# A change to a kernel

A Trainium2 kernel in raw Bass. Each change is traced through the code before it is run; then its result is given, and at the end why.

## The inputs

From the reference program:

~~~python
D_MODEL = 1024
BATCH = 1
SEQ = 1024
DEPTH = 1
DEC_BATCH = 8
DEC_SEQ = 8
PAST_LEN = 256
PAGE_SIZE = 128
BRANCH_W = D_MODEL // 2
GLA_H = 4
GLA_DK = BRANCH_W // (2 * GLA_H)
GLA_DV = BRANCH_W // GLA_H
GLA_LR = 16
GLA_TAU = 16.0
GLA_CHUNK = 64
FOX_HD = 64
FOX_H = BRANCH_W // FOX_HD
FOX_QBLK = 128
CONV_D = BRANCH_W
CONV_W = 3
N_BRANCH = 3
N_EXPERTS = 16
N_GROUPS = 4
EXP_PER_GROUP = N_EXPERTS // N_GROUPS
TOP_K = 2
D_EXPERT = D_MODEL // 4
LN_EPS = 1e-5
DEEPNORM_ALPHA = (2 * DEPTH) ** 0.25
DEEPNORM_BETA = (8 * DEPTH) ** -0.25
IN_SPLITS = (
    ('gla_q', GLA_H * GLA_DK), ('gla_k', GLA_H * GLA_DK), ('gla_v', GLA_H * GLA_DV),
    ('gla_a', GLA_LR), ('gla_r', GLA_H * GLA_DV),
    ('fox_q', FOX_H * FOX_HD), ('fox_k', FOX_H * FOX_HD), ('fox_v', FOX_H * FOX_HD),
    ('fox_f', FOX_H),
    ('conv_b', CONV_D), ('conv_c', CONV_D), ('conv_h', CONV_D),
    ('gate', N_BRANCH * D_MODEL),
)
D_IN = sum(n for _, n in IN_SPLITS)
~~~

The reference program's inputs, by name, type and shape:

~~~text
x_prompt: float32 [1, 1024, 1024]
x_sample: float32 [8, 8, 1024]
cache_fox_k: float32 [1, 20, 128, 8, 64]
cache_fox_v: float32 [1, 20, 128, 8, 64]
cache_fox_logf: float32 [1, 20, 128, 8]
state_gla: float32 [1, 8, 4, 64, 128]
state_conv: float32 [1, 8, 2, 512]
page_table: int32 [8, 2]
w_in: float32 [1, 1024, 7704]
w_gla_a2: float32 [1, 16, 256]
b_gla_a: float32 [1, 256]
gla_norm_g: float32 [1, 512]
b_fox_f: float32 [1, 8]
conv_w: float32 [1, 3, 512]
w_branch: float32 [1, 3, 512, 1024]
w_out: float32 [1, 1024, 1024]
ln1_g: float32 [1, 1024]
ln1_b: float32 [1, 1024]
w_router: float32 [1024, 16]
b_router: float32 [16]
w_e_gate: float32 [1, 16, 1024, 256]
w_e_up: float32 [1, 16, 1024, 256]
w_e_down: float32 [1, 16, 256, 1024]
ln2_g: float32 [1, 1024]
ln2_b: float32 [1, 1024]
~~~

## The kernel

This version passes the check below. Parts that the changes do not touch are left out, as marked.

~~~python
from contextlib import ExitStack
import concourse.bass as bass
import numpy as np
from concourse import mybir
F32 = mybir.dt.float32
F32R = mybir.dt.float32r
I32 = mybir.dt.int32
U32 = mybir.dt.uint32
BF16 = mybir.dt.bfloat16
ALU = mybir.AluOpType
ACT = mybir.ActivationFunctionType
X = mybir.AxisListType.X
D = 1024
KC = D // 128
SEQ = 1024
DB, DT = 8, 8
TOK = SEQ + DB * DT
BW = 512
H_GLA, DK, DV = 4, 64, 128
LR = 16
H_FOX, HD = 8, 64
CHUNK = 64
PAGE = 128
NPAGE = 2
# ... lines 25 to 28 left out
NT = 9
# ... lines 30 to 35 left out
    def __init__(self, eng, sem, start=0):
        self.eng, self.sem, self.n = eng, sem, start
# ... lines 38 to 44 left out
    last = [n for n in nums if n + 1 not in nums]
# ... lines 46 to 56 left out
SLAB = 3 * KC * 128
def weight_views(sh, blocks, chunks):
    two = [part[:, :].rearrange("p (r b k n) -> p r b k n", r=2, b=blocks, k=chunks) for part in (sh.slab_hi, sh.slab_lo)]
    return sh.slab_raw[:, :].rearrange("p (b k n) -> p b k n", b=blocks, k=chunks), two[0], two[1]
# ... lines 61 to 69 left out
def stage_front(nc, sh):
    NCH = SEQ // CHUNK
    RW, RH, RO = 2, 4, 4
    W1, WH = KC * 128, RH * KC * 128
# ... lines 74 to 112 left out
    with ExitStack() as ctx:
        def sb(name, shape, dt=F32):
            return ctx.enter_context(nc.sbuf_tensor("fr_" + name, shape, dt))
        def sem(name):
            return sh.sem("fr_" + name)
# ... lines 118 to 124 stand in the diff
        rest = [wide[:, 4 * NT * DV + TOK * i:4 * NT * DV + TOK * i + TOK] for i in range(5)]
        rs, q, kin, kend = rest[0:2], rest[2], rest[3], rest[4]
        kez_s = kend[0:64, 0:DB * 128].rearrange("p (b n) -> p b n", b=DB)
        T = sb("T", [128, 3, TOK])
# ... lines 129 to 135 stand in the diff
        c_run, c_neg = z, a
        u_s = u[:, SEQ + 2:TOK + 18].rearrange("p (b s) -> p b s", b=DB)
        y_s = y[:, SEQ:TOK].rearrange("p (b s) -> p b s", b=DB)
        qz = sb("qz", [128, 9 * 64])
        kT = sb("kT", [128, 2, 128])
        att, att_s = sb("att", [128, 2, 2, 128]), sb("att_s", [64, 2, 64])
        mask, mask_s = sb("mask", [128, 128], I32), sb("mask_s", [64, 64], I32)
        decay, row_b = sb("decay", [128, NCH + DB]), sb("row_b", [64, DB])
        b_end = sb("b_end", [128, NCH + DB])
# ... lines 145 to 150 left out
        (const, pool_s, cleared, x_tr, x_head, x_tail, w_head, w_tail, unit_mm, s_out, b2_mm, b2_free,
         c_in, act_s, dve_s, sp_ready, lf_ready, c_ready, lf_out, z_ready, b_ready, e12, e3, e4,
         k_ready, q_ready, att_mm, att_ready, kt_out, ds_mm, s_ready, o_mm, o_out, dss_mm, s0_new, kes_ready,
         sg_ready, ss_ready, root_ready, on_ready, oh_ready, ol_ready, st_ready) = (sem(n) for n in (
# ... lines 155 to 157 left out
             "kt_out", "ds_mm", "s_ready", "o_mm", "o_out", "dss_mm", "s0_new", "kes_ready", "sg_ready",
             "ss_ready", "root_ready", "on_ready", "oh_ready", "ol_ready", "st_ready"))
        c_st, sm_st, state_in, gla_st, state_st = (sh.dma_sem("fr_" + n) for n in ("c_st", "sm_st", "state_in", "gla_st", "state_st"))
        o_st = [sh.dma_sem(f"fr_o_st{i}") for i in range(RO)]
        x_in, w_in = ([sem(f"{n}{i}") for i in range(m)] for n, m in (("x_in", NT), ("w_in", RW)))
# ... lines 163 to 165 left out
        sh.front = Shared()
        sh.front.x_in = x_in
        sh.front.units, sh.front.chunks, sh.front.bank2 = (unit_mm, len(units)), (ol_ready, len(chunk)), (b2_free, len(bank2))
        sh.front.unit_free = [(unit_free[i], len(range(i, len(units), 2))) for i in range(2)]
        sh.front.o_st = [(o_st[r], 32 * (len(chunk) // RO)) for r in range(RO)]
        sh.front.gla_st, sh.front.c_st, sh.front.s0_new, sh.front.o_out = (gla_st, 16 * 8), (c_st, 32), (s0_new, 8), (o_out, 2 * NT)
# ... lines 172 to 174 left out
                return sh.ps[0:128 if g < 8 else 64, n % 2, 0:256]
            return sh.ps[:, n % 2, 0:GROUPS[g][1]]
        def freed(eng, kind, i, g):
            n = first_unit[kind, i] + g
# ... lines 179 to 184 stand in the diff
            ch(eng.memset(sh.ident[:, :], 0.0))
            ch(eng.affine_select(out=sh.ident[:, :], in_=sh.ident[:, :], compare_op=ALU.not_equal,
                                 fill=1.0, base=0, pattern=[[-1, 128]], channel_multiplier=1))
            eng.memset(w_raw[:, 0], 0.0).then_inc(cleared, 1)
# ... lines 189 to 211 left out
            for buf in (att[:, :, :, :], att_s[:, :, :], qz[:, :], ss[:, :], S[:, :, :]):
# ... lines 213 to 224 left out
            eng.dma_start(sh.c_dram[1], c_neg).then_inc(c_st, 16)
            eng.wait_ge(lf_out, 1)
            eng.dma_start(sh.prompt_fox_logf[0, 0].rearrange("(t p) h -> p t h", p=128), lf_tm[:, 0:8, :]).then_inc(sm_st, 16)
# ... lines 228 to 247 stand in the diff
                        store_conv(2 * p + 1, i - 3)
            eng.wait_ge(b2_free, bank2["st", 3, 0] + 1)
            eng.dma_start(sh.prompt_conv[0, 0], st_tm[0:2, :]).then_inc(state_st, 16)
            eng.dma_start(sh.sample_conv[0].rearrange("b j c -> (b j) c"), st_tm[2:NS, :]).then_inc(state_st, 16)
            eng.wait_ge(state_st, 32)
            eng.wait_ge(gla_st, 16 * 8)
# ... lines 254 to 256 left out
        def _(eng):
# ... lines 258 to 262 left out
            def load_block(n):
                if n >= RW:
                    eng.wait_ge(w_tail, n - RW + 1)
                eng.dma_start(w_raw[:, n % RW], sh.w_in[0, :, blocks[n]:blocks[n] + 128].rearrange("(k p) n -> p k n", p=128)
                              ).then_inc(w_in[n % RW], 16)
# ... lines 268 to 270 left out
            for col, at, n in ((FF, 0, H_FOX), (GA, 32, LR)):
                eng.dma_start(w_raw[:, 0, :, at:at + n], sh.w_in[0, :, col:col + n].rearrange("(k p) n -> p k n", p=128)
# ... lines 273 to 287 left out
        def _(eng):
            def work(n, k0, k1):
# ... lines 290 to 301 left out
                elif kind == "v":
                    b, m = place_of(block_of[kind, i]), 128 if g < 8 else 64
                    for k in range(k0, k1):
                        for j, (x, w) in enumerate(((sh.xh, w_hi), (sh.xl, w_hi), (sh.xh, w_lo))):
                            mm = eng.matmul(out, x[:, k, 128 * g:128 * g + m], w[:, b:b + 2, k, :],
                                            start=(k == 0 and j == 0), stop=(k == KC - 1 and j == 2), skip_group_check=True)
                else:
                    b, (t0, tn) = place_of(block_of[kind, i]), GROUPS[g]
                    for k in range(k0, k1):
                        for j, (w, x) in enumerate(((w_hi, sh.xh), (w_hi, sh.xl), (w_lo, sh.xh))):
                            mm = eng.matmul(out, w[:, b, k, :], x[:, k, t0:t0 + tn],
                                            start=(k == 0 and j == 0), stop=(k == KC - 1 and j == 2), skip_group_check=True)
# ... lines 314 to 353 left out
            def transpose_out(p, i):
# ... lines 355 to 358 left out
                    n = 128 if t < 8 else 64
                    mm = eng.transpose(sh.ps[:, 2, 128 * (t % 4):128 * (t % 4) + n], v[0:n, p, t, 128 * h:128 * h + 128],
                                       sh.ident[0:n, 0:n])
# ... lines 362 to 374 stand in the diff
                if t >= 1:
# ... lines 376 to 406 stand in the diff
                    eng.wait_ge(kes_ready, p + 1)
                    eng.wait_ge(s_ready, s_count(p, NCH))
# ... lines 409 to 416 stand in the diff
                for t in ts:
                    transpose_x(t)
                eng.wait_ge(x_tail, 6 * (g + 1))
# ... lines 420 to 429 left out
            for p in range(2):
# ... lines 431 to 445 left out
                for b2 in range(4):
                    new_sample_state(p, b2)
                    fill(p, 3 * NT + b2)
# ... lines 449 to 464 left out
        def _(eng):
            def head(n):
# ... lines 467 to 472 left out
                eng.wait_ge(w_in[n % RW], 16 * (n // RW + 1) + (16 if n % RW == 0 else 0))
                eng.activation(w_hi[:, place_of(n)], w_raw[:, n % RW], ACT.Copy).then_inc(w_head, 1)
            def x_heads(e0, e1):
                for e in range(e0, e1):
# ... lines 477 to 479 left out
                    eng.activation(sh.xh[:, 4 * half:4 * half + 4, 128 * t:128 * t + n],
                                   sh.ps[:, 2 + e % 6, :].rearrange("p (k n) -> p k n", k=4)[:, :, 0:n],
                                   ACT.Copy).then_inc(x_head, 1)
            def place(n):
# ... lines 484 to 488 left out
                if kind == "s":
                    if g == 0:
                        eng.wait_ge(c_in, 96)
                    eng.activation(gaT[:, t0:t0 + tn], bank[32:48, :], ACT.Copy).then_inc(s_out, 1)
# ... lines 493 to 500 left out
                elif kind == "v":
                    eng.activation(v[0:128 if g < 8 else 64, i, g, :], bank, ACT.Copy).then_inc(free, 1)
# ... lines 503 to 507 left out
                elif kind == "c":
# ... lines 509 to 511 left out
                    eng.activation(c_sb[i][:, t0:t0 + tn], bank, ACT.Copy).then_inc(free, 1)
# ... lines 513 to 518 left out
            def out_head(c, src):
                if c >= RO:
                    eng.wait_ge(o_st[c % RO], 32 * (c // RO))
                eng.activation(oh[:, c % RO, 0:src.shape[1]], src, ACT.Copy).then_inc(oh_ready, 1)
            def serve(p, slot):
                for n in finished(p, slot):
                    place(n)
            def copy_state(c):
                eng.wait_ge(b2_mm, bank2["st", c, 0] + 1)
                eng.activation(st_tm[:, 128 * c:128 * c + 128], sh.ps[0:NS, 2, 0:128], ACT.Copy).then_inc(b2_free, 1)
# ... lines 529 to 540 stand in the diff
                out_head(chunk["o", p, i], rs[i // 3][:, t0:t0 + tn])
            def first(kind, i):
                return first_unit[kind, i]
            ch = Chain(eng, act_s)
            def magnitude(p):
                if p == 1:
                    eng.wait_ge(gla_st, 64)
# ... lines 548 to 590 left out
            for p in range(2):
# ... lines 592 to 597 left out
                for b2 in range(4):
                    serve(p, 3 * NT + b2)
# ... lines 600 to 627 left out
        def _(eng):
            ch = Chain(eng, dve_s)
            def tail(n):
# ... lines 631 to 635 left out
                eng.tensor_tensor(w_lo[:, place_of(n)], w_raw[:, n % RW], f32(w_hi[:, place_of(n)]), ALU.subtract).then_inc(w_tail, 1)
            def x_tails(e0, e1):
                for e in range(e0, e1):
                    t, half = divmod(e, 2)
                    n = 128 if t < 8 else 64
                    at = (slice(None), slice(4 * half, 4 * half + 4), slice(128 * t, 128 * t + n))
                    eng.wait_ge(x_head, e + 1)
                    eng.tensor_tensor(sh.xl[at], sh.ps[:, 2 + e % 6, :].rearrange("p (k n) -> p k n", k=4)[:, :, 0:n],
                                      f32(sh.xh[at]), ALU.subtract).then_inc(x_tail, 1)
            def place(n, between=None):
# ... lines 646 to 649 left out
                    eng.wait_ge(unit_mm, n + 1)
                if kind == "k":
                    eng.wait_ge(e12, 2 * i + 2)
                    eng.wait_ge(e4, i + 1)
                    if i == 0 and g == 0:
                        eng.wait_ge(c_st, 32)
                    if i == 1 and g == 0:
                        eng.wait_ge(o_mm, NT)
                        eng.wait_ge(dss_mm, 4)
                    eng.tensor_tensor(kin[:, t0:t0 + tn], bank, T[:, 2, t0:t0 + tn], ALU.mult)
                    eng.tensor_tensor(kend[:, t0:t0 + tn], bank, T[:, 0, t0:t0 + tn], ALU.mult).then_inc(free, 1)
                    if g == 2:
                        for m in range(3):
                            freed(eng, "k", i, m)
                        eng.sem_inc(k_ready, 1)
                elif kind == "q":
                    eng.scalar_tensor_tensor(out=q[:, t0:t0 + tn], in0=bank, scalar=DK ** -0.5, in1=T[:, 1, t0:t0 + tn],
                                             op0=ALU.mult, op1=ALU.mult).then_inc(free, 1)
                    if g == 2:
# ... lines 669 to 672 left out
                        else:
                            eng.wait_ge(gla_st, 32)
                            ch(eng.memset(S[:, 0, :], 0.0))
                        eng.sem_inc(s_ready, 1)
                        eng.tensor_copy(qz[:, :].rearrange("p (b s) -> p b s", s=72)[:, :, 0:DT],
# ... lines 678 to 704 left out
            def convolve(c, between):
# ... lines 706 to 710 left out
                for j in (1, 2):
                    eng.scalar_tensor_tensor(out=y[:, 0:SEQ], in0=u[:, j:j + SEQ], scalar=tap[j], in1=y[:, 0:SEQ],
                                             op0=ALU.mult, op1=ALU.add)
                    ch(eng.scalar_tensor_tensor(out=y_s, in0=u_s[:, :, j:j + DT], scalar=tap[j], in1=y_s,
                                                op0=ALU.mult, op1=ALU.add))
# ... lines 716 to 729 left out
            def log_decay(p):
# ... lines 731 to 733 left out
                eng.tensor_tensor_scan(T[:, 0, :], again[:, :], T[:, 2, :], 0.0, ALU.mult, ALU.add).then_inc(b_ready, 1)
            def to_chunk_end(p):
                eng.wait_ge(e12, 2 * p + 2)
                ch(eng.tensor_copy(decay[:, 0:NCH], T[:, 1, CHUNK - 1:SEQ:CHUNK]))
                ch(eng.tensor_copy(decay[:, NCH:], T[:, 1, SEQ + DT - 1:TOK:DT]))
                ch(eng.tensor_copy(b_end[:, 0:NCH], T[:, 0, CHUNK - 1:SEQ:CHUNK]))
                ch(eng.tensor_copy(b_end[:, NCH:], T[:, 0, SEQ + DT - 1:TOK:DT]))
                bp = T[:, 0, 0:SEQ].rearrange("p (c s) -> p c s", s=CHUNK)
                bs = T[:, 0, SEQ:TOK].rearrange("p (c s) -> p c s", s=DT)
                ch(eng.tensor_tensor(bp, bp, b_end[:, 0:NCH].unsqueeze(2).broadcast_to([128, NCH, CHUNK]), ALU.subtract))
                eng.tensor_tensor(bs, bs, b_end[:, NCH:].unsqueeze(2).broadcast_to([128, DB, DT]),
                                  ALU.subtract).then_inc(e3, 1)
            def small_sums():
# ... lines 747 to 749 left out
                ch(eng.tensor_tensor_scan(c_run[:, 0:SEQ], again[0:H_FOX, 1:2].broadcast_to([H_FOX, SEQ]), logf[:, 0:SEQ], 0.0,
                                          ALU.mult, ALU.add))
                eng.tensor_tensor_scan(c_run[:, SEQ:TOK], again[0:H_FOX, SEQ:TOK], logf[:, SEQ:TOK], 0.0, ALU.mult,
                                       ALU.add).then_inc(c_ready, 1)
# ... lines 754 to 761 left out
            def place_k(p, t):
                n = 128 if t < 8 else 64
                eng.wait_ge(b2_mm, bank2["k", p, t] + 1)
                if t < 8:
# ... lines 766 to 769 left out
                    eng.tensor_copy(kT[:, t % 2, :], sh.ps[:, 2, 0:128]).then_inc(b2_free, 1)
                    eng.wait_ge(b2_free, bank2["k", p, t] + 1)
                    eng.sem_inc(kt_out, 1)
                else:
                    for b in range(DB):
                        last = eng.tensor_scalar(kez_s[:, b, :], sh.ps[0:64, 2, 0:128], row_b[:, b:b + 1], None, ALU.mult)
# ... lines 776 to 778 left out
                    eng.sem_inc(kt_out, 1)
            def mask_scores(p, t):
                i = NT * p + t
                eng.wait_ge(att_mm, i + 1)
                if t < 8:
                    if t >= 2:
                        eng.wait_ge(o_mm, i - 1)
                    eng.copy_predicated(att[:, t % 2, :, :], mask[:, :].unsqueeze(1).broadcast_to([128, 2, 128]), sh.ps[:, 3:5, 0:128]).then_inc(att_ready, 1)
                else:
                    eng.copy_predicated(att_s[:, :, :], mask_s[:, :].unsqueeze(1).broadcast_to([64, 2, 64]), sh.ps[0:64, 3:5, 0:64]).then_inc(att_ready, 1)
            def carry(p, t):
                i = NT * p + t
                eng.wait_ge(ds_mm, 8 * p + t + 1)
                for c in range(2):
                    m = 2 * t + c
                    eng.wait_ge(s_ready, s_count(p, m))
                    if m >= 3 and c == 1:
# ... lines 796 to 805 stand in the diff
                eng.wait_ge(dss_mm, 4 * p + b2 + 1)
# ... lines 807 to 816 stand in the diff
                eng.tensor_scalar(ss[:, :], ss[:, :], 1.0 / DV, EPS, ALU.mult, ALU.add).then_inc(ss_ready, 1)
                eng.wait_ge(root_ready, p + 1)
                ch(eng.reciprocal(rstd[:, :], ss[:, :]))
                ov = v[:, p].rearrange("p t (h n) -> p (t h) n", h=2)
                eng.tensor_tensor(ov[:, 0:16], ov[:, 0:16], rstd[:, 0:16].unsqueeze(2).broadcast_to([128, 16, DV]), ALU.mult)
                eng.tensor_tensor(ov[0:64, 16:18], ov[0:64, 16:18], rstd[0:64, 16:18].unsqueeze(2).broadcast_to([64, 2, DV]),
                                  ALU.mult).then_inc(on_ready, 1)
            def gate_out(p, i):
# ... lines 825 to 827 left out
                at = rs[h][:, t0:t0 + tn]
                eng.scalar_tensor_tensor(out=at, in0=sh.ps[:, 2, 0:tn], scalar=gnorm[:, 2 * p + h:2 * p + h + 1], in1=at,
# ... lines 830 to 855 left out
            for p in range(2):
# ... lines 857 to 867 left out
                for b2 in range(4):
                    if b2 != 1 or not in_taps:
                        carry_sample(p, b2)
                    serve(p, 3 * NT + b2, lambda: carry_sample(p, 1))
# ... lines 872 to 896 left out
def head_fox(sh, eng, n):
    w_raw = sh.slab_raw[:, 0:2 * D].rearrange("p (b k n) -> p b k n", b=2, k=KC)
    w_hi = sh.slab_hi[:, 0:4 * D].rearrange("p (b k n) -> p b k n", b=4, k=KC)
    eng.wait_ge(sh.fox_w_in[n % 2], 16 * (n // 2 + 1))
    eng.activation(w_hi[:, n % 4], w_raw[:, n % 2], ACT.Copy).then_inc(sh.fox_head, 1)
def tail_fox(sh, eng, n):
    w_raw = sh.slab_raw[:, 0:2 * D].rearrange("p (b k n) -> p b k n", b=2, k=KC)
# ... lines 904 to 906 left out
def stage_fox(nc, sh):
    RW, RH = 2, 4
# ... lines 909 to 911 left out
    with ExitStack() as ctx:
        def sb(name, shape, dt=F32):
            return ctx.enter_context(nc.sbuf_tensor("fx_" + name, shape, dt))
        def sem(name):
            return sh.sem("fx_" + name)
        W1, WH = KC * 128, RH * KC * 128
        w_raw = sh.slab_raw[:, 0:RW * W1].rearrange("p (b k n) -> p b k n", b=RW, k=KC)
        w_hi, w_lo = (part[:, 0:WH].rearrange("p (b k n) -> p b k n", b=RH, k=KC) for part in (sh.slab_hi, sh.slab_lo))
        kT = sh.slab_raw[:, RW * W1:RW * W1 + 768].rearrange("p (b n) -> p b n", b=2)
# ... lines 921 to 940 left out
        sh.fox = Shared()
        sh.fox.pv_done, sh.fox.oT_lo, sh.fox.v_st, sh.fox.k_st = (
            (pv_done, 2 * NQ), (oT_lo, NQ), (v_st, 32), (k_st, 32 * 4))
        sh.fox.o_st = [(o_st[i], 32 * (NQ // 2)) for i in range(2)]
# ... lines 945 to 959 left out
        def last(table, Q, h=None):
# ... lines 961 to 1013 left out
        def _(eng):
            eng.dma_start(sh.pages[:, :], sh.page_table.rearrange("b p -> (b p)").unsqueeze(0)).then_inc(pages_in, 16)
            for n in range(RW, NBLK):
                eng.wait_ge(w_tail, n - RW + 1)
# ... lines 1018 to 1024 left out
        def _(eng):
            def open_unit(n):
                if n < kq_unit(1, 0, 0):
                    if n >= 4:
                        eng.wait_ge(unit_free, n - 3)
                    elif n == 0:
                        eng.wait_ge(*sh.front.s0_new)
                        eng.wait_ge(*sh.front.o_out)
# ... lines 1033 to 1047 left out
            def project(p, m, g, k0, k1):
# ... lines 1049 to 1055 left out
                for k in range(k0, k1):
                    for j, (w, x) in enumerate(((w_hi, sh.xh), (w_hi, sh.xl), (w_lo, sh.xh))):
                        mm = eng.matmul(out, w[:, b % RH, k, :], x[:, k, t0:t0 + tn],
                                        start=(k == 0 and j == 0), stop=(k == KC - 1 and j == 2), skip_group_check=True)
# ... lines 1060 to 1075 left out
            def transpose_keys(p, g):
# ... lines 1077 to 1080 left out
                for i in range(3):
                    m = 128 if 3 * g + i < 8 else 64
                    mm = eng.transpose(sh.ps[0:m, 5 + C % 2, 128 * i:128 * i + 128],
                                       kT[:, g % 2, 128 * i:128 * i + m], sh.ident[:, :])
                mm.then_inc(p_tr, 1)
            def scores(Q):
                p, qt = divmod(Q, 8)
                eng.wait_ge(tails, 6 * p + 3 + (qt // 3 if Q else 2) + 1)
                at = slice(128 * qt, 128 * qt + 128)
                for c in range(n_chunk(Q)):
# ... lines 1091 to 1095 left out
                    for j, (qq, kk) in enumerate(((qh, kh), (qh, kl), (ql, kh))):
                        for h in range(2):
                            r = slice(64 * h, 64 * h + 64)
                            mm = eng.matmul(sh.ps[:, s_bank(Q, h, c), 0:n], qq[r, at], kk[r, p % 2, k0:k0 + n],
                                            start=(j == 0), stop=(j == 2 and not diag), skip_group_check=True)
                    if diag:
                        for h in range(2):
                            mm = eng.matmul(sh.ps[:, s_bank(Q, h, c), n - 128:n], ident16[:, :], mpos[:, :], start=False,
                                            stop=True, skip_group_check=True)
# ... lines 1105 to 1150 left out
        def _(eng):
# ... lines 1152 to 1156 left out
            def place_values(half, t):
# ... lines 1158 to 1161 left out
                eng.activation(out, sh.ps[0:m, unit_bank(n), 0:256], ACT.Copy).then_inc(unit_free, 1)
            def copy_out(p, m, g):
# ... lines 1164 to 1170 left out
                eng.activation(kT[:, i % 2, 0:tn], sh.ps[:, unit_bank(n), 0:tn], ACT.Copy).then_inc(unit_free, 1)
                return kT[:, i % 2, :]
            def place_keys(p, g):
# ... lines 1174 to 1180 left out
                eng.activation(kh[:, p % 2, t0:t0 + pn], raw[:, 0:pn], ACT.Copy).then_inc(k_head, 1)
                if g == 2:
                    eng.activation(sh.kTs[:, p, :], raw[:, pn:tn], ACT.Copy)
            def place_queries(p, g):
# ... lines 1185 to 1197 left out
                eng.activation(qh[:, t0:t0 + pn], raw[:, 0:pn], ACT.Copy, scale=-HD ** -0.5).then_inc(q_head, 1)
# ... lines 1199 to 1210 left out
            def store_key_tiles(p, g):
# ... lines 1212 to 1215 left out
                if g < 2:
                    eng.activation(k_tm[:, 3 * g:3 * g + 3, :], sh.ps[:, 5 + C % 2, 0:384].rearrange("p (t n) -> p t n", t=3),
                                   ACT.Copy).then_inc(pt_out, 1)
                else:
                    eng.activation(k_tm[:, 6:8, :], sh.ps[:, 5 + C % 2, 0:256].rearrange("p (t n) -> p t n", t=2), ACT.Copy)
                    eng.activation(k_tm[0:64, 8, :], sh.ps[0:64, 5 + C % 2, 256:384], ACT.Copy).then_inc(pt_out, 1)
# ... lines 1222 to 1227 left out
            def place_probs(Q, h):
                if Q >= 1:
                    eng.wait_ge(pv_done, 2 * (Q - 1) + h + 1)
                for c in range(n_chunk(Q)):
# ... lines 1232 to 1234 left out
                    eng.activation(PT[:, h, 4 * c:4 * c + nt, :].rearrange("p t n -> p (t n)"),
                                   sh.ps[:, 5 + C % 2, 0:128 * nt], ACT.Copy).then_inc(pt_out, 1)
            def out_head(Q):
# ... lines 1238 to 1240 left out
                eng.activation(oh[:, Q % 2, :], oT, ACT.Copy).then_inc(oT_hi, 1)
# ... lines 1242 to 1253 left out
            eng.wait_ge(*sh.front.gla_st)
# ... lines 1255 to 1388 left out
def head_gates(sh, eng, n):
# ... lines 1390 to 1392 left out
    eng.activation(hi[:, n % 2, :, ks], raw[:, :, ks], ACT.Copy, scale=gate_scale(n)).then_inc(sh.g_head, 1)
# ... lines 1394 to 1397 left out
    eng.scalar_tensor_tensor(out=lo[:, n % 2, :, ks], in0=raw[:, :, ks], scalar=gate_scale(n), in1=f32(hi[:, n % 2, :, ks]),
                             op0=ALU.mult, op1=ALU.subtract).then_inc(sh.g_split, 1)
def head_half(sh, eng, c):
    raw, hi, _lo = weight_views(sh, 2, 12)
    eng.wait_ge(sh.g_loaded, 64)
    eng.activation(hi[:, 1, c, 0:8], raw[:, c, 0:8], ACT.Copy).then_inc(sh.half_head, 1)
# ... lines 1404 to 1417 left out
def out_m_heads(sh, eng, t, ks=slice(0, KC)):
    at = slice(128 * t, min(128 * t + 128, TOK))
    eng.activation(sh.xh[:, ks, at], sh.m[:, ks, at], ACT.Copy).then_inc(sh.m_head, 1)
def out_m_tails(sh, eng, t, ks=slice(0, KC), part=1):
    at = slice(128 * t, min(128 * t + 128, TOK))
    eng.wait_ge(sh.m_head, m_count(t, part))
    eng.tensor_tensor(sh.xl[:, ks, at], sh.m[:, ks, at], f32(sh.xh[:, ks, at]), ALU.subtract).then_inc(sh.m_tail, 1)
def stage_gates(nc, sh):
# ... lines 1426 to 1433 left out
    with ExitStack() as ctx:
        def sb(name, shape, dt=F32):
            return ctx.enter_context(nc.sbuf_tensor("gt_" + name, shape, dt))
# ... lines 1437 to 1453 left out
        late = [sh.m[:, fb, :] for fb in range(8)]
        after, ones = late[5][:, 0:128], late[5][:, 128:256]
        bias = late[5][0:SEL, 768:768 + KN]
        P = late[6][:, 0:2 * KN].rearrange("p (b n) -> p b n", b=2)
        qz = late[7][:, 0:1024].rearrange("p (c j b s n) -> p c j b s n", c=4, j=2, b=4, s=2)
        def KT(i):
            at = SLAB + 2 * SLAB * (i % DB // 4) + 12 * 128 * (i % 4) + 8 * 128
# ... lines 1461 to 1466 left out
        sh.gates = Shared()
        gate_mm, sg_ready = sh.gate_mm, sh.sg_ready
        (o_in, br_mm, mul_done, m_done) = (sem(n) for n in ("o_in", "br_mm", "mul_done", "m_done"))
        sh.gates.br_mm, sh.gates.m_done = (br_mm, 3 * UJ), (m_done, 3 * UJ)
# ... lines 1471 to 1478 left out
        def page(eng, i):
            g, b = divmod(i, DB)
            at = b * NPAGE + g
# ... lines 1482 to 1573 left out
        def _(eng):
# ... lines 1575 to 1612 left out
            def decay():
# ... lines 1614 to 1619 left out
                eng.matmul(out[:, 128:256], logf[1], after[:, :], start=True, stop=True,
                           skip_group_check=True).then_inc(past_mm, 1)
            def row_scores(p):
# ... lines 1623 to 1627 left out
                eng.matmul(out, sel[:, p, :], bias[:, :], start=False, stop=True, skip_group_check=True).then_inc(s_mm, 1)
# ... lines 1629 to 1638 left out
            def weigh_values(p):
                cc = slice(128 * p, 128 * p + 128)
# ... lines 1641 to 1644 left out
                eng.matmul(sh.ps[:, s_bank(p), 0:128], PTn[:, p % 2, :], sh.vs[:, cc], start=True, stop=False,
                           skip_group_check=True)
# ... lines 1647 to 1733 left out
        def _(eng):
# ... lines 1735 to 1743 left out
            def place_keys(i):
# ... lines 1745 to 1749 left out
                eng.activation(KT(i).rearrange("p c n -> p (c n)"), sh.ps[:, 0, :], ACT.Copy).then_inc(k_out, 1)
# ... lines 1751 to 1756 left out
            def place_probs(p):
# ... lines 1758 to 1760 left out
                eng.activation(PT[:, p % 2, :, 0, :, 0, :], probs(0), ACT.Copy).then_inc(pt_out, 1)
# ... lines 1762 to 1811 left out
            for j in (1, 2):
                for s in range(4):
# ... lines 1814 to 1821 left out
                    elif s == 2:
                        eng.wait_ge(br_mm, UJ * j + 6 * s + 6)
                        eng.wait_ge(sh.pre_in, 16)
                        eng.activation(sh.slab_hi[:, 0:SLAB], sh.slab_raw[:, :], ACT.Copy).then_inc(sh.pre_head, 1)
# ... lines 1826 to 1832 left out
        def _(eng):
# ... lines 1834 to 1859 left out
            def multiply(v):
# ... lines 1861 to 1863 left out
                eng.scalar_tensor_tensor(out=sh.m[:, fb, t0:t0 + tn], in0=sh.m[:, fb, t0:t0 + tn], scalar=1.0,
                                         in1=sh.ps[:, branch_bank(v), 0:tn], op0=ALU.add, op1=ALU.mult).then_inc(m_done, 1)
            def accumulate(j, v):
# ... lines 1867 to 1872 left out
                eng.tensor_tensor(sh.m[:, fb, t0:t0 + tn], sh.m[:, fb, t0:t0 + tn], sg[:, v % 4, 0:tn],
                                  ALU.add).then_inc(m_done, 1)
# ... lines 1875 to 1961 left out
    ch(eng.reduce_max(best, value, axis=X))
    if n == 1:
        ch(eng.scalar_tensor_tensor(out=out, in0=value, scalar=best, in1=desc, op0=ALU.is_equal, op1=ALU.mult))
# ... lines 1965 to 1969 left out
def pick_two(sh, eng, ch, c, ts):
# ... lines 1971 to 1974 left out
    at = 0
# ... lines 1976 to 1984 left out
    ch(eng.scalar_tensor_tensor(out=pm, in0=sh.oh1[:, ts, :], scalar=-4.0, in1=pm, op0=ALU.mult, op1=ALU.add))
    first_max(sh, eng, ch, c, ts, pm, sh.v2[:, ts], sh.oh2[:, ts, :], NE)
def stage_out(nc, sh):
    TB = 3
    with ExitStack() as ctx:
        def sb(name, shape, dt=F32):
            return ctx.enter_context(nc.sbuf_tensor("wo_" + name, shape, dt))
# ... lines 1992 to 2014 left out
        sh.early.desc = sb("desc", [128, NE])
        stored = [sh.dma_sem(f"wo_stored{i}") for i in range(TB)]
        sh.rows_stored = [(stored[i], stores_done(NT // TB, i)) for i in range(TB)]
# ... lines 2018 to 2128 left out
        def _(eng):
            def x1T_copy(t):
                if t == 0:
                    eng.wait_ge(w_tail, KC - TB)
                for half in range(2):
# ... lines 2134 to 2136 left out
                    eng.activation(x1T[:, 4 * half:4 * half + 4, :],
                                   sh.ps[:, 6 + half, :].rearrange("p (k n) -> p k n", k=4), ACT.Copy).then_inc(x1T_out, 1)
# ... lines 2139 to 2144 left out
            for k in range(TB, KC):
                eng.wait_ge(w_in[k - TB], 16 + 16)
                eng.activation(w_hi[k], w_raw[:, k - TB, :], ACT.Copy).then_inc(w_head, 1)
# ... lines 2148 to 2176 left out
        def _(eng):
            ch = Chain(eng, dve_s)
            def logits(t):
                eng.wait_ge(lg_mm, t + 1)
                eng.tensor_tensor(sh.lg[:, t, :], sh.ps[:, 6, 0:NE], brb[:, :], ALU.add).then_inc(lg_out, 1)
            def residual(t):
                eng.wait_ge(mix_mm, t + 1)
                eng.wait_ge(x_in[t % 2], 16 * (t // 2 + 1) if t < 8 else 16 * 6)
                eng.scalar_tensor_tensor(out=x[:, t % 2, :], in0=x[:, t % 2, :], scalar=ALPHA,
                                         in1=sh.ps[:, 2 * (t % TB):2 * (t % TB) + 2, :].rearrange("p a n -> p (a n)"),
                                         op0=ALU.mult, op1=ALU.add).then_inc(r_ready, 1)
# ... lines 2188 to 2191 left out
                eng.tensor_scalar(mv[:, 1:2], mv[:, 1:2], EPS, None, ALU.add).then_inc(var_ready, 1)
            def last_residual():
# ... lines 2194 to 2205 left out
                eng.tensor_scalar(mv[:, 1:2], mv[:, 1:2], EPS, None, ALU.add).then_inc(var_ready, 1)
            def last_normalise():
                t = NT - 1
                for half in range(2):
# ... lines 2210 to 2218 left out
                    eng.scalar_tensor_tensor(out=x1[:, t % TB, cols], in0=x[:, t % 2, cols], scalar=rstd, in1=bb[:, cols],
                                             op0=ALU.mult, op1=ALU.add).then_inc(last_x1, 1)
                eng.wait_ge(last_x1, 2)
                eng.sem_inc(x1_ready, 1)
            def normalise(t):
# ... lines 2224 to 2230 left out
                eng.scalar_tensor_tensor(out=x1[:, t % TB, :], in0=x[:, t % 2, :], scalar=rstd, in1=bb[:, :],
                                         op0=ALU.mult, op1=ALU.add).then_inc(x1_ready, 1)
# ... lines 2233 to 2271 left out
def routing(nc, sh, ctx, mo):
    def sb(name, shape, dt=F32):
        return ctx.enter_context(nc.sbuf_tensor("rt_" + name, shape, dt))
    def sem(name):
        return ctx.enter_context(nc.semaphore("rt_" + name))
# ... lines 2277 to 2280 left out
    last = slice(NT - 1, NT)
# ... lines 2282 to 2290 left out
    before_, ones = sb("before", [128, 128]), sb("ones", [128, 128])
# ... lines 2292 to 2298 left out
    late = mo.y[:, :, :].rearrange("p a n -> p (a n)")
# ... lines 2300 to 2305 left out
    class Parts:
# ... lines 2307 to 2346 left out
        def choose(eng):
# ... lines 2348 to 2406 left out
            eng.tensor_scalar(mo.after[:, :], incl[0:1, :], 1.0, None, ALU.add).then_inc(mo.plan_ready, 1)
# ... lines 2408 to 2414 left out
def stage_experts(nc, sh):
    with ExitStack() as ctx:
        def sb(name, shape, dt=F32):
            return ctx.enter_context(nc.sbuf_tensor("mo_" + name, shape, dt))
        def sem(name):
            return ctx.enter_context(nc.semaphore("mo_" + name))
# ... lines 2421 to 2432 left out
        mo.eid, mo.after = sb("eid", [128, 1], I32), sb("after", [1, NE], I32)
# ... lines 2434 to 2509 left out
        def _(eng):
# ... lines 2511 to 2516 left out
            def add_rows(i):
# ... lines 2518 to 2520 left out
                eng.indirect_dma_start(out=sh.acc_dram[:, :],
                                       out_offset=bass.IndirectOffsetOnAxis(ap=mo.slot_idx[:, i:i + 1], axis=0),
                                       in_=y[:, i % RY, :], in_offset=None, compute_op=ALU.add).then_inc(y_st[i % RY], 16)
# ... lines 2524 to 2628 left out
        def _(eng):
            def head_in(i, m, buf, sem):
# ... lines 2631 to 2635 left out
                eng.activation(hi_gu[:, i % 2, :, m, :], from_raw(buf, side, KC), ACT.Copy).then_inc(sem, 1)
            def head_down(i):
# ... lines 2638 to 2642 left out
                eng.activation(hi_d[:, :, :], from_raw(raw_d, side, 2), ACT.Copy).then_inc(head_d, 1)
            def last_head_down():
# ... lines 2645 to 2649 left out
                for f in range(2):
                    eng.activation(hi_d[:, f, :], from_raw(raw_d, side, 2)[:, f, :], ACT.Copy).then_inc(head_part, 1)
            def x_heads(i):
                if i >= 2:
                    eng.wait_ge(gu_mm, i - 1)
                for half in range(2):
                    eng.wait_ge(x_tr, 2 * i + half + 1)
                    eng.activation(xh[:, i % 2, 4 * half:4 * half + 4, :],
                                   sh.ps[:, half, :].rearrange("p (k n) -> p k n", k=4), ACT.Copy).then_inc(x_head, 1)
# ... lines 2659 to 2663 left out
            def h_head(i):
# ... lines 2665 to 2667 left out
                eng.activation(hh[:, :, :], sh.ps[:, 4, 0:256].rearrange("p (f n) -> p f n", f=2), ACT.Copy).then_inc(hh_ready, 1)
            def y_copy(i, halves=range(2)):
                if i >= RY:
                    eng.wait_ge(y_st[i % RY], 16 * (i // RY))
                for half in halves:
                    eng.wait_ge(y_mm, 2 * i + half + 1)
                    eng.activation(y[:, i % RY, 512 * half:512 * half + 512], sh.ps[:, 5 + half, :],
                                   ACT.Copy).then_inc(y_out, 1)
# ... lines 2676 to 2707 left out
            for t in range(NT):
# ... lines 2709 to 2712 left out
                eng.activation(negmean[:, c], total_of[:, c], ACT.Copy, scale=-1.0 / D).then_inc(mean_ready, 1)
# ... lines 2714 to 2718 left out
        def _(eng):
# ... lines 2720 to 2787 left out
            def normalise(t):
# ... lines 2789 to 2795 left out
                eng.scalar_tensor_tensor(out=total(t), in0=y[:, t % 2, :], scalar=rstd[:, c], in1=bb,
                                         op0=ALU.mult, op1=ALU.add).then_inc(o_ready, 1)
# ... lines 2798 to 2803 left out
def build(nc, ins, outs, upto=99):
    sh = Shared()
    sh.x_prompt = ins["x_prompt"]
    sh.x_sample = ins["x_sample"]
    sh.cache_fox_k = ins["cache_fox_k"]
    sh.cache_fox_v = ins["cache_fox_v"]
    sh.cache_fox_logf = ins["cache_fox_logf"]
    sh.state_gla = ins["state_gla"]
    sh.state_conv = ins["state_conv"]
    sh.page_table = ins["page_table"]
    sh.w_in = ins["w_in"]
    sh.w_gla_a2 = ins["w_gla_a2"]
    sh.b_gla_a = ins["b_gla_a"]
    sh.gla_norm_g = ins["gla_norm_g"]
    sh.b_fox_f = ins["b_fox_f"]
    sh.conv_w = ins["conv_w"]
    sh.w_branch = ins["w_branch"]
    sh.w_out = ins["w_out"]
    sh.ln1_g = ins["ln1_g"]
    sh.ln1_b = ins["ln1_b"]
    sh.w_router = ins["w_router"]
    sh.b_router = ins["b_router"]
    sh.w_e_gate = ins["w_e_gate"]
    sh.w_e_up = ins["w_e_up"]
    sh.w_e_down = ins["w_e_down"]
    sh.ln2_g = ins["ln2_g"]
    sh.ln2_b = ins["ln2_b"]
    sh.y_prompt = outs["y_prompt"]
    sh.y_sample = outs["y_sample"]
    sh.prompt_fox_k = outs["prompt_fox_k"]
    sh.prompt_fox_v = outs["prompt_fox_v"]
    sh.prompt_fox_logf = outs["prompt_fox_logf"]
    sh.prompt_gla = outs["prompt_gla"]
    sh.prompt_conv = outs["prompt_conv"]
    sh.sample_fox_k = outs["sample_fox_k"]
    sh.sample_fox_v = outs["sample_fox_v"]
    sh.sample_fox_logf = outs["sample_fox_logf"]
    sh.sample_gla = outs["sample_gla"]
    sh.sample_conv = outs["sample_conv"]
    sh.oT_hi = nc.dram_tensor("oT_hi", [3, BW, TOK], F32, kind="Internal").ap()
    sh.oT_lo = nc.dram_tensor("oT_lo", [3, BW, TOK], F32, kind="Internal").ap()
    sh.x1_dram = nc.dram_tensor("x1_dram", [128 + TOK, D], F32, kind="Internal").ap()
    sh.acc_dram = nc.dram_tensor("acc_dram", [128 + TOK, D], F32, kind="Internal").ap()
    sh.c_dram = nc.dram_tensor("c_dram", [4, H_FOX, TOK], F32, kind="Internal").ap()
    with ExitStack() as ctx:
        def sb(name, shape, dt=F32):
            return ctx.enter_context(nc.sbuf_tensor(name, shape, dt))
# ... lines 2851 to 2854 left out
        sh.sem = sem
        sh.dma_sem = lambda name: ctx.enter_context(nc.semaphore(name))
        sh.ps = ctx.enter_context(nc.psum_tensor("ps", [128, 8, 512], F32))
        sh.ident = sb("ident", [128, 128])
        sh.fox_w_in = [sem("fox_w_in0"), sem("fox_w_in1")]
        sh.fox_head, sh.fox_tail = sem("fox_head"), sem("fox_tail")
        sh.gate_mm, sh.sg_ready = sem("gate_mm"), sem("sg_ready")
        sh.half_head, sh.half_tail = sem("half_head"), sem("half_tail")
        sh.g_loaded, sh.g_head, sh.g_split = sem("g_loaded"), sem("g_head"), sem("g_split")
        sh.pre_in, sh.pre_head, sh.pre_tail = sem("pre_in"), sem("pre_head"), sem("pre_tail")
        sh.m_head, sh.m_tail = sem("m_head"), sem("m_tail")
        sh.lg = sb("lg", [128, NT, NE])
        sh.oh1, sh.oh2 = sh.ps[:, 0, 0:NT * NE].rearrange("p (t e) -> p t e", e=NE), sh.lg
        sh.v1, sh.v2 = (sh.ps[:, 0, NT * (NE + i):NT * (NE + i) + NT] for i in range(2))
        with ExitStack() as dense, nc.Block() as sh.block:
# ... lines 2870 to 2873 left out
            sh.slab_raw = dense.enter_context(nc.sbuf_tensor("slab_raw", [128, SLAB], F32))
# ... lines 2875 to 2888 left out
            dense.enter_context(nc.sbuf_tensor("m_space", [128, KC, TOK], F32))
# ... lines 2890 to 2920 left out
~~~

## The check

Each version is built for the chip and then run in the instruction-level simulator with its race detector on. The run must end, and the outputs must be finite and agree with the reference within bounds. A version can fail by a data race, a semaphore race, a deadlock, NaN or inf, wrong values, a read of memory that it has not written, or a refusal by the build. The simulator fills memory that was never written with NaN and refuses most reads of bytes that still belong to an earlier tile. The race detector takes semaphore waits and drains, with what follows from them, as order. Queue order serves between TensorE's matmuls and transposes, except in the row-tile case below; on another engine it does not order a compute instruction's write after an earlier compute instruction's read, whatever the distance. It also counts as data races, when nothing orders them, two engines on one PSUM bank and 32-partition quadrant, reads included; two matmuls from different row tiles of one tiling mode into one bank and quadrant; and two Pool instructions in which different Q7 cores both read or both write the same 16 partitions, the cores being counted from each operand's start partition. A wait on an engine's compute instruction covers its earlier compute instructions. Most reads of SBUF or PSUM bytes last written under another tensor's name are refused, padding included.

## Change 1, to the kernel above

~~~diff
--- before.py
+++ after.py
@@ -118,7 +118,7 @@
         w_raw = sh.slab_raw[:, 0:RW * W1].rearrange("p (b k n) -> p b k n", b=RW, k=KC)
         w_hi, w_lo = (part[:, 0:WH].rearrange("p (b k n) -> p b k n", b=RH, k=KC) for part in (sh.slab_hi, sh.slab_lo))
         oh, ol = (part[:, WH:WH + RO * 512].rearrange("p (b n) -> p b n", b=RO) for part in (sh.slab_hi, sh.slab_lo))
-        S = sh.slab_raw[:, RW * W1:RW * W1 + 4 * 2 * DV].rearrange("p (b n) -> p b n", b=4)
+        S = sh.slab_raw[:, RW * W1:RW * W1 + 4 * DV].rearrange("p (b n) -> p b n", b=4)
         wide = sb("wide", [128, 4 * NT * DV + 5 * TOK])
         x_tm = wide[:, 0:NT * D].rearrange("p (t n) -> p t n", t=NT)
         v = wide[:, 0:4 * NT * DV].rearrange("p (b t n) -> p b t n", b=2, t=NT)
@@ -129,7 +129,7 @@
         sg = T[:, 0, 0:768].rearrange("p (b n) -> p b n", b=2)
         rows = T[0:19, 1, 0:BW]
         late = T[:, 1:3, :].rearrange("p a n -> p (a n)")
-        S0 = late[:, 0:DB * 2 * DV].rearrange("p (b n) -> p b n", b=DB)
+        S0 = late[:, 0:DB * DV].rearrange("p (b n) -> p b n", b=DB)
         c_sb = [T[:, 0, :], q, T[:, 0, :], q]
         y, u = sb("y", [128, TOK]), sb("u", [128, TOK + 18])
         z, logf, a = kend[0:H_FOX, :], y[0:H_FOX, :], u[0:H_FOX, 0:TOK]
@@ -179,6 +179,10 @@
             eng.wait_ge(unit_free[n % 2], n // 2 + 1)
         def s_count(p, m):
             return (NCH + 1) * p + m + 1
+        def out_bank(n, h):
+            return sh.ps[0:n, 5 + 2 * h, 256:256 + DV]
+        def half(i):
+            return slice(64 * i, 64 * i + 64)
         @block.gpsimd
         def _(eng):
             ch = Chain(eng, const)
@@ -228,20 +232,19 @@
             eng.dma_start(sh.sample_fox_logf[0].rearrange("b t h -> (b t) h"), lf_tm[0:64, 8, :]).then_inc(sm_st, 16)
             for p in range(2):
                 eng.wait_ge(q_ready, p + 1)
-                ch(eng.memset(S0, 0.0))
                 for h in range(2):
-                    eng.dma_start(S0[64 * h:64 * h + 64, :, 128 * h:128 * h + 128],
+                    eng.dma_start(S0[64 * h:64 * h + 64],
                                   sh.state_gla[0, :, 2 * p + h].rearrange("b k v -> k b v")).then_inc(state_in, 16)
                 eng.wait_ge(s_ready, s_count(p, NCH))
                 for h in range(2):
                     eng.dma_start(sh.prompt_gla[0, 0, 2 * p + h],
-                                  S[64 * h:64 * h + 64, NCH % 4, 128 * h:128 * h + 128]).then_inc(gla_st, 16)
+                                  S[64 * h:64 * h + 64, NCH % 4, :]).then_inc(gla_st, 16)
                 for g in range(3):
                     store_conv(2 * p, g)
                 eng.wait_ge(s0_new, 4 * (p + 1))
                 for h in range(2):
                     eng.dma_start(sh.sample_gla[0, :, 2 * p + h].rearrange("b k v -> k b v"),
-                                  S0[64 * h:64 * h + 64, :, 128 * h:128 * h + 128]).then_inc(gla_st, 16)
+                                  S0[64 * h:64 * h + 64]).then_inc(gla_st, 16)
                 for i in range(6):
                     store_gla(p, i)
                     if i >= 3:
@@ -362,13 +365,13 @@
                 mm.then_inc(b2_mm, 1)
             def attend(p, t):
                 n, i = 128 if t < 8 else 64, NT * p + t
-                tok = slice(128 * t, 128 * t + n)
                 if i >= 1:
                     eng.wait_ge(att_ready, i)
-                for h in range(2):
-                    r = slice(64 * h, 64 * h + 64)
-                    mm = eng.matmul(sh.ps[0:n, 3 + h, 0:n], kin[r, tok], q[r, tok], start=True, stop=True,
-                                    skip_group_check=True)
+                for c in range(n // 64):
+                    tok = slice(128 * t + 64 * c, 128 * t + 64 * c + 64)
+                    for h in range(2):
+                        mm = eng.matmul(sh.ps[half(c), 3 + h, half(c)], kin[half(h), tok], q[half(h), tok], start=True,
+                                        stop=True, skip_group_check=True)
                 mm.then_inc(att_mm, 1)
             def new_state(p, t):
                 eng.wait_ge(kt_out, NT * p + t + 1)
@@ -376,31 +379,36 @@
                     eng.wait_ge(s_ready, s_count(p, 2 * t))
                 elif p == 1:
                     eng.wait_ge(s0_new, 4)
+                if NT * p + t >= 1:
+                    eng.wait_ge(o_out, NT * p + t)
                 for c in range(2):
-                    r = slice(64 * c, 64 * c + 64)
-                    mm = eng.matmul(sh.ps[:, 5 + c, 0:256], kT[r, t % 2, :], v[r, p, t, :], start=True, stop=True,
-                                    skip_group_check=True)
+                    for h in range(2):
+                        mm = eng.matmul(sh.ps[half(h), 5 + c, 0:DV], kT[half(c), t % 2, half(h)],
+                                        v[half(c), p, t, 128 * h:128 * h + 128], start=True, stop=True,
+                                        skip_group_check=True)
                 mm.then_inc(ds_mm, 1)
             def outputs(p, t):
                 n, i = 128 if t < 8 else 64, NT * p + t
-                out = sh.ps[0:n, 7, 0:256]
                 if i >= 1:
                     eng.wait_ge(o_out, i)
                 eng.wait_ge(att_ready, i + 1)
+                eng.wait_ge(s_ready, s_count(p, 2 * t + 1 if t < 8 else NCH))
                 for h in range(2):
                     a_ = att[:, t % 2, h, :] if t < 8 else att_s[:, h, :]
-                    eng.matmul(out[:, 128 * h:128 * h + 128], a_, v[0:n, p, t, 128 * h:128 * h + 128],
-                               start=(h == 0), stop=False, skip_group_check=True)
+                    eng.matmul(out_bank(n, h), a_, v[0:n, p, t, 128 * h:128 * h + 128], start=True, stop=False,
+                               skip_group_check=True)
                 if t < 8:
                     for c in range(2):
-                        eng.wait_ge(s_ready, s_count(p, 2 * t + c))
-                        mm = eng.matmul(out[64 * c:64 * c + 64, :], q[:, 128 * t + 64 * c:128 * t + 64 * c + 64],
-                                        S[:, (2 * t + c) % 4, :], start=False, stop=True, skip_group_check=True)
+                        at = 128 * t + 64 * c
+                        for h in range(2):
+                            mm = eng.matmul(out_bank(n, h)[half(c), :], q[half(h), at:at + 64],
+                                            S[half(h), (2 * t + c) % 4, :], start=False, stop=True, skip_group_check=True)
                 else:
                     eng.wait_ge(state_in, 32 * (p + 1))
                     for b in range(DB):
-                        mm = eng.matmul(out, qz[:, 64 * b:64 * b + 64], S0[:, b, :], start=False, stop=(b == DB - 1),
-                                        skip_group_check=True)
+                        for h in range(2):
+                            mm = eng.matmul(out_bank(n, h), qz[half(h), 64 * b:64 * b + 64], S0[half(h), b, :], start=False,
+                                            stop=(b == DB - 1), skip_group_check=True)
                 mm.then_inc(o_mm, 1)
             def new_sample_state(p, b2):
                 if b2 == 0:
@@ -409,8 +417,10 @@
                 else:
                     eng.wait_ge(s0_new, 4 * p + b2)
                 for e in range(2):
-                    mm = eng.matmul(sh.ps[:, 5 + e, 0:256], kez_s[:, 2 * b2 + e, :], v[0:64, p, NT - 1, :], start=True,
-                                    stop=True, skip_group_check=True)
+                    for h in range(2):
+                        mm = eng.matmul(sh.ps[half(h), 5 + e, 0:DV], kez_s[:, 2 * b2 + e, half(h)],
+                                        v[0:64, p, NT - 1, 128 * h:128 * h + 128], start=True, stop=True,
+                                        skip_group_check=True)
                 mm.then_inc(dss_mm, 1)
             eng.wait_ge(const, 2)
             for g, ts in enumerate((range(4), range(4, NT), ())):
@@ -529,12 +539,13 @@
             def copy_out(p, t):
                 n, i = 128 if t < 8 else 64, NT * p + t
                 eng.wait_ge(o_mm, i + 1)
+                if t == NT - 1:
+                    eng.wait_ge(s0_new, 4 * (p + 1))
                 for h in range(2):
-                    eng.activation(sh.ps[0:n, 7, 256 + 128 * h:384 + 128 * h], sh.ps[0:n, 7, 128 * h:128 * h + 128], ACT.Square,
+                    eng.activation(sh.ps[0:n, 5 + 2 * h, 384:512], out_bank(n, h), ACT.Square,
                                    accum_out=ss[0:n, 2 * t + h:2 * t + h + 1])
-                if t == NT - 1:
-                    eng.wait_ge(dss_mm, 4 * (p + 1))
-                eng.activation(v[0:n, p, t, :], sh.ps[0:n, 7, 0:256], ACT.Copy).then_inc(o_out, 1)
+                eng.activation(v[0:n, p, t, :].rearrange("p (h n) -> p h n", h=2), sh.ps[0:n, 5:8:2, 256:256 + DV],
+                               ACT.Copy).then_inc(o_out, 1)
             def gla_head(p, i):
                 t0, tn = WINDOWS[i % 3]
                 eng.wait_ge(b2_free, bank2["o", p, i] + 1)
@@ -796,10 +807,8 @@
                         eng.wait_ge(o_mm, i)
                     new, old = S[:, (m + 1) % 4], S[:, m % 4]
                     d = decay[:, m:m + 1]
-                    eng.scalar_tensor_tensor(out=new[0:64, 0:128], in0=old[0:64, 0:128], scalar=d[0:64],
-                                             in1=sh.ps[0:64, 5 + c, 0:128], op0=ALU.mult, op1=ALU.add)
-                    eng.scalar_tensor_tensor(out=new[64:128, 128:256], in0=old[64:128, 128:256], scalar=d[64:128],
-                                             in1=sh.ps[64:128, 5 + c, 128:256], op0=ALU.mult, op1=ALU.add).then_inc(s_ready, 1)
+                    eng.scalar_tensor_tensor(out=new, in0=old, scalar=d, in1=sh.ps[:, 5 + c, 0:DV], op0=ALU.mult,
+                                             op1=ALU.add).then_inc(s_ready, 1)
             def carry_sample(p, b2):
                 if b2 == 0:
                     eng.wait_ge(o_mm, NT * (p + 1))
@@ -807,10 +816,8 @@
                 for e in range(2):
                     b = 2 * b2 + e
                     d = decay[:, NCH + b:NCH + b + 1]
-                    for h in range(2):
-                        r, cc = slice(64 * h, 64 * h + 64), slice(128 * h, 128 * h + 128)
-                        last = eng.scalar_tensor_tensor(out=S0[r, b, cc], in0=S0[r, b, cc], scalar=d[r],
-                                                        in1=sh.ps[r, 5 + e, cc], op0=ALU.mult, op1=ALU.add)
+                    last = eng.scalar_tensor_tensor(out=S0[:, b, :], in0=S0[:, b, :], scalar=d, in1=sh.ps[:, 5 + e, 0:DV],
+                                                    op0=ALU.mult, op1=ALU.add)
                 last.then_inc(s0_new, 1)
             def normalise(p):
                 eng.wait_ge(o_out, NT * (p + 1))
~~~

### Trace

1. The diff, hunk by hunk.
- `S` goes from [128,4,256] to [128,4,128] in `slab_raw`.
- `S0` goes from [128,8,256] to [128,8,128] in `late`, a view of `T[:, 1:3]`.
- New helpers: `out_bank(n,h)` is bank 5+2h (5 or 7), columns 256:384; `half(i)`.
- Pool queue: `ch(eng.memset(S0, 0.0))` is removed; four DMAs are re-sliced (`state_in`, `gla_st`).
- `attend`: 64×64 blocks into banks 3 and 4.
- `new_state`: new wait on `o_out`; four matmuls into halves of banks 5 and 6, columns 0:128.
- `outputs`: banks 5 and 7; the `s_ready` wait is hoisted; state matmuls contract over 64 rows.
- `new_sample_state`: four matmuls, banks 5 and 6.
- `copy_out`: `s0_new` replaces `dss_mm`; Square scratch at 384:512; copy from `5:8:2`.
- `carry`, `carry_sample`: one 128-partition instruction each.

2. Shapes and coverage. With the memset gone, is all of `S0` written? Two DMAs write `S0[0:64]` and `S0[64:128]`, each [64,8,128], against `state_gla` as "k b v" with DK=64, DB=8, DV=128. Together they fill all 1024 columns on 128 partitions. `S` slot 0 comes from `memset(S[:, 0, :], 0.0)` or from the Pool memset list; slots 1 to 3 are written whole by `carry`. Both views shrink, so no space grows.

3. Waits lost with the memset. The queue still has `wait_ge(q_ready, p + 1)` ahead of the DMAs, and the memset needed the same order against earlier readers of `T`. For p=1, the p=0 stores read `S0`. The printed `wait_ge(gla_st, 64)` in `magnitude(1)` counts 2×16 + 2×16 = 64, all four stores of p=0. How it chains to `q_ready` lies in lines left out. The memset also advanced the chain's counter; whether another engine waits on that count is not printed.

4. `attend`. For t=0: c=0,h=0 writes partitions 0:64, bank 3, columns 0:64, operands on rows 0:64; c=0,h=1 goes to bank 4 with rows 64:128; c=1 repeats on partitions 64:128, columns 64:128. Row tile 0 always targets bank 3 and row tile 64 always bank 4, so two row tiles never meet in a bank here. For t=8, `n // 64` = 1 and the block is `ps[0:64, 3:5, 0:64]`, exactly what `mask_scores` reads.

5. Off-diagonal blocks. `copy_predicated` reads `sh.ps[:, 3:5, 0:128]`, but `ps[0:64, 3, 64:128]` and `ps[64:128, 3, 0:64]` are no longer written by `attend`. Were they ever written? `x_heads` reads `sh.ps[:, 2 + e % 6, :]`, so the x transposes filled banks 2 to 7 under the name `ps`; e=1 and e=2 cover banks 3 and 4 for t=0 and t=1, all 512 columns. The bytes are finite and stale. They stay out of `att` only if `mask` is zero off the 64-blocks. Its construction is left out; `outputs` adds state per 64-token chunk, which needs a block-diagonal mask.

6. `new_state` tiles. c=0 uses rows 0:64 into bank 5, c=1 rows 64:128 into bank 6; h picks output partitions 0:64 or 64:128. The output is kT[64 tokens, 64 dk]ᵀ × v[64 tokens,128] = [64,128], matching `ps[half(h), 5+c, 0:DV]`. Each has `start=True, stop=True`, in separate quadrants. `new_sample_state` uses rows 0:64 throughout.

7. State matmuls in `outputs`. h=0 uses rows 0:64 into bank 5; h=1 uses rows 64:128 into bank 7. Bank 5 therefore sees row tile 0 from `new_state` (c=0) and from `outputs` (h=0); bank 7 sees row tile 64. The first matmuls use 128 rows, another tiling mode. At t=8, `att_s[:, 1, :]` sits on rows 0:64 with 64 columns and writes `ps[0:64, 7, 256:384]`; then `qz[half(1), 0:64]` with rows 64:128 and 64 columns writes the same `out_bank(64, 1)`. Both are 64×64 tiles, from row tiles 0 and 64, into bank 7, quadrants 0 and 1. Is there order between them? Between them stand only the h=0 matmul and `wait_ge(state_in, 32 * (p + 1))`, which waits on a DMA semaphore and not on a TensorE completion. The Trainium skill, page "PSUM — Partial Sum Buffer", states that different row tiles may not access one bank at once and that software has to synchronise them. Before the change the second matmul used all 128 rows of `qz`, so this pair did not exist. No printed line orders the pair: it fits the check's definition of a data race, on every schedule, at p=0, t=8.

8. Written-bits. `outputs` starts with `start=True` into bank 5, clearing the bits of the whole bank on the written quadrants; data at 0:128 survives. A `new_state` between the start and the accumulating matmuls would break the sum, but these are issued inside one call of `outputs`. Banks 5 and 7 each get their own start, so accumulation holds.

9. Bank 5 shared by three engines. TensorE in `outputs(p,t)` against VectorE in `carry(p,t)`: the hoisted wait is `s_count(p, 2t+1)` = 2t+2 for p=0. Count 1 comes from the q placement; `carry` m=0 raises it to 2, and m=2t raises it to 2t+2. That is the c=0 instruction, the reader of bank 5, so it has finished. c=1 reads bank 6 only. For t=8, `s_count(0,16)` = 17 covers all carries. ScalarE `copy_out(p,t)` waits `o_mm ≥ i+1`, after that same carry.

10. `new_state(p,t)` against `copy_out(p,t-1)`: `wait_ge(o_out, NT*p+t)` orders it after the Copy. `carry(p,t)` follows through `ds_mm`. Could this wait lock? `o_out ≥ t` needs `outputs(p,t-1)` issued earlier on the TensorE queue. The schedule loop is left out, so this cannot be settled. In `carry`, `wait_ge(o_mm, i)` appears only at `m >= 3 and c == 1`, which allows but does not require `new_state(t)` ahead of `outputs(t-1)`.

11. Sample tail. `copy_out(p,8)` waits `s0_new ≥ 4(p+1)`, after all VectorE reads of bank 5, which follow `dss_mm`; that covers the dropped wait. `carry_sample(p,0)` waits `o_mm ≥ 9(p+1)`. Does `new_sample_state(p,0)` collide with `copy_out(p,7)` reading bank 5? Its printed waits are `kes_ready` and `s_ready`. If `outputs(p,8)` precedes it, the wait `o_out ≥ i` = 9p + 8 there covers it; the order is in lines left out. `new_state(1,0)` waits `o_out ≥ 9` and `s0_new ≥ 4`.

12. Operand legality. `carry` has one PSUM input, and its SBUF operands start at partition 0. `ps[0:n, 5:8:2, 256:384]` steps two banks along the partition, shape [n,2,128], equal to the rearranged `v`. The Square writes fp32 to PSUM columns that the Copy does not read. Matmul operand pairs start on equal partitions, 0 or 64.

13. Weighing. The finding of step 7 is certain from printed lines: two 64×64 row tiles write bank 7, partitions 0:64, in `outputs(0,8)` with no TensorE completion wait between them. The lock of step 10 and the collision of step 11 are only possible and rest on unprinted scheduling. The forecast is a PSUM data race in the sample tile's output matmuls.

Verdict before the run: it fails with a data race (chance of passing: 30 in 100).

### Result

The version failed with a data race.

~~~text
PsumBankConflict: PSUM bank conflict (core 0): PE WRITE(ps) and the earlier PE WRITE(ps) both use PSUM bank 7, partitions 0-31, and nothing orders them: the earlier instruction is PE instruction #1125 and engine PE is only synchronized with PE instructions through #1075. PSUM collision: two Tensor Engine matmuls from different row tiles (stationary operands at SBUF partitions 0 and 64, tiling mode 64x64) write the same PSUM bank quadrant (partitions 0-63 and 0-63) without ordering. The PE array runs different row tiles of one tiling mode concurrently; on trn2 this is NRT error 1004 (PSUM_COLLISION) at 4 or more fp32 columns per matmul and silently wrong sums at 1-2 columns.
Prior Instruction I-1546 :  PE Matmult out=[dt.float32@ps_set+3840:[[4096, 64], [1, 128]]] in=[dt.float32@fr_wide_set+2176:[[10048, 64], [1, 128]], dt.float32@fr_att_s_set+64:[[128, 64], [1, 64]]] start_tensor_calc=True stop_tensor_calc=False tile_size=(64, 64) tile_position=(0, 0) 
Current Instruction I-1549 :  PE Matmult out=[dt.float32@ps_set+3840:[[4096, 64], [1, 128]]] in=[dt.float32@fr_T_set+209984:[[3264, 64], [1, 128]], dt.float32@fr_qz_set+36864:[[576, 64], [1, 64]]] start_tensor_calc=False stop_tensor_calc=False tile_size=(64, 64) tile_position=(64, 0) 
~~~

## Trying a fix

Step 7 found it: I-1546 is the `att_s` matmul for h=1, row tile 0, and I-1549 the `qz[half(1)]` matmul, row tile 64, both 64x64 into bank 7. PE #1125 stands unordered. The repair restores a 128-row first matmul, as at t<8, which keeps the halved state.

~~~diff
--- before.py
+++ after.py
@@ -139,5 +139,5 @@
         qz = sb("qz", [128, 9 * 64])
         kT = sb("kT", [128, 2, 128])
-        att, att_s = sb("att", [128, 2, 2, 128]), sb("att_s", [64, 2, 64])
+        att, att_s = sb("att", [128, 2, 2, 128]), sb("att_s", [128, 2, 64])
         mask, mask_s = sb("mask", [128, 128], I32), sb("mask_s", [64, 64], I32)
         decay, row_b = sb("decay", [128, NCH + DB]), sb("row_b", [64, DB])
@@ -396,5 +396,5 @@
                 for h in range(2):
                     a_ = att[:, t % 2, h, :] if t < 8 else att_s[:, h, :]
-                    eng.matmul(out_bank(n, h), a_, v[0:n, p, t, 128 * h:128 * h + 128], start=True, stop=False,
+                    eng.matmul(out_bank(n, h), a_, v[:, p, t, 128 * h:128 * h + 128], start=True, stop=False,
                                skip_group_check=True)
                 if t < 8:
@@ -797,5 +797,5 @@
                     eng.copy_predicated(att[:, t % 2, :, :], mask[:, :].unsqueeze(1).broadcast_to([128, 2, 128]), sh.ps[:, 3:5, 0:128]).then_inc(att_ready, 1)
                 else:
-                    eng.copy_predicated(att_s[:, :, :], mask_s[:, :].unsqueeze(1).broadcast_to([64, 2, 64]), sh.ps[0:64, 3:5, 0:64]).then_inc(att_ready, 1)
+                    eng.copy_predicated(att_s[0:64, :, :], mask_s[:, :].unsqueeze(1).broadcast_to([64, 2, 64]), sh.ps[0:64, 3:5, 0:64]).then_inc(att_ready, 1)
             def carry(p, t):
                 i = NT * p + t
~~~

The first sample matmul now spans 128 rows, so it shares no tiling mode with the 64x64 state matmuls; the same pairing got past t<8. Rows 64:128 of `att_s` are likely zeroed by the buffer loop, and those rows of `v` at t=8 hold finite x values of `x_tm` in `fr_wide`. No semaphore or column is added. The risks are a left-out use of `att_s`, and the unprinted order behind steps 10 and 11. Chance of passing: 77 in 100.

The patched version passed the check.

The run confirms that the first sample matmul on 128 rows ends the conflict and that no second fault shows; the patched version was not run on a chip. It cures the fault and keeps the halved state, giving up the 64-row contraction of that matmul. "The same pairing got past t<8" is inexact: there the first matmul has 128 columns, here 64. "Restores" is wrong for the sample tile: before the change its first matmul contracted over 64 rows (`v[0:n, ...]` with n = 64), and the 128 rows were those of the `qz` matmul. Zeroed rows of `att_s` and finite `v` rest on left-out lines.

## Why change 1 failed

The check and the Trainium skill, page "PSUM — Partial Sum Buffer", give the rule: two row tiles of one tiling mode may not write one bank and quadrant unordered. Before the change `qz[:, ...]` took all 128 rows, so the sample tile's two matmuls had different modes. A chip would be harmed where the writes overlap: status 1004 from 4 fp32 columns, and these write 128 (not run).

The trace in hindsight. Step 1 miscounts: the diff re-slices three DMA statements (one on `state_in`, two on `gla_st`), six transfers per `p`, not four. Step 7 decided the case and holds.

Steps 3, 5, 10 and 11 rested on left-out lines: the chain behind `q_ready`, the build of `mask` and the x transposes, and the schedule loop. The patched version still leaves the memset out and keeps the 64×64 `attend`, the `o_out` wait in `new_state` and the waits of `new_sample_state`. In the simulator, then, the lock of step 10, the collision of step 11 and stale off-diagonal scores did not appear; on the chip these are not run.

To carry over. When a 128-row matmul is split into 64-row halves, list for each PSUM bank every matmul that writes it, with tile size and operand start partition, including the short last tile where another operand also drops to 64×64. Two different row tiles of one tiling mode that write one bank and quadrant need an order that covers the completion of the earlier matmul, such as a wait on its increment or on that of a later TensorE matmul or transpose. Otherwise the pair has to be avoided, for example with another bank or, as here, by letting one of the two take all 128 rows, with zeros in the padding of one operand and finite values in the other.
